# A change to a kernel

A Trainium2 kernel in raw Bass. Each change is traced through the code before it is run; then its result is given, and at the end why.

## The inputs

From the reference program:

~~~python
D_MODEL = 1024
BATCH = 1
SEQ = 512
DEPTH = 1
HEAD_DIM = 64
ROPE_THETA = 10000.0
NORM_EPS = 1e-6
NEG = -1e30
NSA_HEADS = 12
NSA_KV_GROUPS = 3
NSA_HPG = NSA_HEADS // NSA_KV_GROUPS
CMP_BLOCK = 32
CMP_STRIDE = 16
CMP_HIDDEN = 256
SLC_BLOCK = 64
SLC_TOPK = 16
WIN_SIZE = 512
SLC_Q_BLOCK = 64
WIN_Q_BLOCK = 128
DIL_PAIRS = ((128, 1), (512, 4), (2048, 16))
DIL_GROUPS = len(DIL_PAIRS)
DIL_HPG = 4
DIL_HEADS = DIL_GROUPS * DIL_HPG
DIL_NKEYS = max(w // d + 1 for w, d in DIL_PAIRS)
DIL_Q_BLOCK = 128
D_FF = 4 * D_MODEL
Q_A_COLS = NSA_HEADS * HEAD_DIM
KV_A_COLS = NSA_KV_GROUPS * HEAD_DIM
GATE_A_COLS = 3 * NSA_HEADS
QKV_B_COLS = DIL_HEADS * HEAD_DIM
IN_SIZES = (Q_A_COLS, KV_A_COLS, KV_A_COLS, KV_A_COLS, KV_A_COLS, KV_A_COLS, KV_A_COLS,
            GATE_A_COLS, QKV_B_COLS, QKV_B_COLS, QKV_B_COLS, D_MODEL, D_MODEL)
IN_COLS = sum(IN_SIZES)
SPLIT_POINTS = tuple(int(c) for c in np.cumsum(IN_SIZES)[:-1])
DEPTH_2 = 2
DIFF_HEADS = 4
SB_HEADS = 8
def setup_inputs(seed=0):
    out = dict(first_inputs(seed))
    for name, value in second_inputs(seed + 1).items():
        if name != "x":
            out[name + "_2"] = value
    return out
def setup_inputs(seed=0):
    import zlib
    import numpy as np
    out = dict(_drawn_inputs(seed))
    spreads = {}
    factors = {'norm1_g': 8.0,
     'q_norm_a': 8.0,
     'k_norm_cmp': 8.0,
     'k_norm_slc': 8.0,
     'k_norm_win': 8.0,
     'cmp_k_pos': 4.713,
     'q_norm_b': 8.0,
     'k_norm_b': 8.0,
     'norm2_g': 2.931,
     'norm_attn_2': 4.731,
     'b_gate_2': 8.0,
     'diff_lambda_2': 5.814,
     'diff_subln_2': 29.142,
     'norm_ffn_2': 4.293,
     'norm_final_2': 7.961}
    for name, (base, spread) in spreads.items():
        noise = np.random.default_rng([zlib.crc32(name.encode()), seed]).standard_normal(out[name].shape)
        drawn = base * np.exp(spread * noise) if base else spread * noise
        out[name] = __import__('jax').numpy.asarray(drawn.astype(out[name].dtype))
    for name, factor in factors.items():
        out[name] = (out[name] * factor).astype(out[name].dtype)
    return out
~~~

## The kernel

This version passes the check below. Parts that the changes do not touch are left out, as marked.

~~~python
from contextlib import ExitStack
import concourse.bass as bass
from concourse import mybir
F32 = mybir.dt.float32
F32R = mybir.dt.float32r
BF16 = mybir.dt.bfloat16
ALU = mybir.AluOpType
ACT = mybir.ActivationFunctionType
AX_X = mybir.AxisListType.X
P = 128
S = 512
D = 1024
QT = S // P
KT = D // P
HD = 64
HALF = HD // 2
# ... lines 17 to 23 stand in the diff
CMP_N, CMP_PAD, CMP_STRIDE, CMP_LEN = 31, 32, 16, 32
CMP_HID = 256
DIL_GROUPS, DIL_HPG = 3, 4
BLK = 4
RAW_RING, SPLIT_RING = 2, 3
# ... lines 29 to 31 left out
N_MASK = 7
# ... lines 33 to 35 left out
M_ALL = N_MASK * P + QT * CMP_PAD
class Block:
    def __init__(self, pieces, split=True):
        self.pieces, self.split = pieces, split
        self.kts = max(p[5] + p[2] for p in pieces)
        self.width = max(p[6] + p[4] for p in pieces)
class Panel:
    def __init__(self, blocks, width, kts=None, rope=None, turn=False, twice=False, query=False, dest=None, tile0=0,
                 col=0, src=None, up=False, group=0, tiles=0, split_at=None):
        self.blocks, self.width, self.kts = blocks, width, kts
        self.rope, self.turn, self.twice, self.query = rope, turn, twice, query
        self.dest, self.tile0, self.col, self.src = dest, tile0, col, src
# ... lines 48 to 52 left out
        at, ps = 0, []
# ... lines 54 to 58 left out
    return Panel(blocks, at, kts=kts, **what)
def make_plan():
    w = "w_in"
    qa, kc, ks, vs, kw, vw, gn = 0, 768, 1152, 1344, 1536, 1728, 1920
# ... lines 63 to 66 left out
            panel([(w, qa, 512)], rope=G_QA, dest="qa", tile0=0, query=True),
            panel([(w, qa + 512, 256)], rope=G_QA, dest="qa", tile0=4, query=True),
            panel([(w, ks, 192)], rope=G_KS, dest="ks", tile0=0, twice=True),
            panel([(w, kw, 192)], rope=G_KW, dest="kw", tile0=0, twice=True),
# ... lines 71 to 115 left out
    for kind, panels, how in first + layer:
# ... lines 117 to 130 left out
def attention_units(who):
    units, sets = [], 0
    for i in range(QT):
# ... lines 134 to 146 stand in the diff
                for g in range(DIL_GROUPS):
                    for hh in range(2):
                        j0 = max(0, i - 1) if g == 0 else 0
                        off, own = ((BAND, CAUSAL), (MOD4, MOD4C), (MOD16, MOD16C))[g]
                        units.append(dict(i=i, h=g * DIL_HPG + h0 + hh, br=g, set=sets, slot=g * 2 + hh, size=6, vd=HD,
                                          head0=h0, width=(i + 1 - j0) * P, j0=j0, nj=i + 1 - j0,
                                          masks=[((j - j0) * P, own if j == i else off) for j in range(j0, i + 1)]))
                sets += 1
        if who == "diff":
            for h0 in range(0, 4, 2):
                for hh in range(2):
                    for c in range(2):
                        units.append(dict(i=i, h=(h0 + hh) * 2 + c, br=c, set=sets, slot=hh * 2 + c, size=4, vd=P,
                                          head0=h0, width=w, j0=0, nj=i + 1, masks=diag))
                sets += 1
        if who == "stick":
            for h in range(8):
# ... lines 164 to 169 stand in the diff
    stages = first + layer
    blocks, n_split, n_direct = [], 0, 0
    layer_block0 = None
    for n, (kind, panels, how) in enumerate(stages):
# ... lines 174 to 184 left out
        last = n == len(first) - 1 or n == len(stages) - 1 or stages[n + 1][0] == "compress"
# ... lines 186 to 188 left out
    def adds(stage):
        kind, panels, how = stage
# ... lines 191 to 205 left out
        if kind == "attend":
            units, sets = attention_units(how["who"])
            n = len(units)
            a.update(scores=n, probs=n, probs_turned=n, pT_act=n // 2, pT_dve=n // 2, outs=n, combined=sets)
            if how["who"] == "stick":
# ... lines 211 to 216 stand in the diff
                a.update(lam_dots=1, lam_exps=1)
        if kind == "subln":
            a.update(squares=1, mean=1, root=1, roped=1)
# ... lines 220 to 230 left out
        a.update(split_blocks=spl)
# ... lines 232 to 235 left out
    for n, st in enumerate(stages):
# ... lines 237 to 241 left out
    def value(st, name, n, loop):
        v = st[2]["base"].get(name, 0) + n
        return v if loop is None else v + loop * per_layer[name]
    with ExitStack() as ctx:
        def sb(name, shape, dt=F32, scope=ctx):
            return scope.enter_context(nc.sbuf_tensor(name, shape, dt))
# ... lines 248 to 255 left out
        masks = sb("masks", [P, M_ALL], BF16)
        ident_b = sb("ident_b", [P, P], BF16)
        gains = sb("gains", [P, 6, HD])
        gcos, gsin = sb("gcos", [P, QT, HD]), sb("gsin", [P, QT, HD])
        small = sb("small", [P, 192])
# ... lines 261 to 263 left out
        pos_col = sb("pos_col", [P, 2, 16])
        w2_sb = sb("w2_sb", [P, 2, 2, HD])
        lam_in = sb("lam_in", [P, 4 * HD])
        lam_init = sb("lam_init", [P, 2])
# ... lines 268 to 273 stand in the diff
            stage_s, stage_t = sb("stage_s", [P, QT, BANK], F32, r), sb("stage_t", [P, QT, BANK], F32, r)
            stage_u = sb("stage_u", [P, QT, BANK], F32, r)
        with ExitStack() as r:
# ... lines 277 to 287 stand in the diff
            stick_after = sb("stick_after", [P, 2, BANK], F32, r)
        sb("mid_space", [P, 2 * KT * S])
        dest = {}
        with ExitStack() as r:
# ... lines 292 to 298 stand in the diff
                                       sb("hid_h", [P, 2, 192], F32, r2))
                cmp_b = sb("cmp_b", [P, 2, 2], F32, r2)
                kc_n, kc_t = sb("kc_n", [P, HD], F32, r2), sb("kc_t", [P, HD], F32, r2)
                kc_u = sb("kc_u", [P, 2 * HD], F32, r2)
            with ExitStack() as r2:
                y_nsa = sb("y_nsa", [P, QT, 768], F32, r2)
        with ExitStack() as r:
            dest["qb"], dest["kb"] = sb("q_dil", [P, 6, S], F32, r), sb("k_dil", [P, 6, S], F32, r)
            v_dil = sb("v_dil", [P, QT, 768], F32, r)
# ... lines 308 to 320 stand in the diff
        with ExitStack() as r:
            gate_T = sb("gate_T", [P, 16, S], F32, r)
            part_a, part_b = sb("part_a", [P, 2, S], F32, r), sb("part_b", [P, 2, S], F32, r)
# ... lines 324 to 328 left out
        ps = [ctx.enter_context(nc.psum_tensor(f"bank{b}", [P, BANK], F32)) for b in range(8)]
# ... lines 330 to 334 left out
        setup = sem("setup")
# ... lines 336 to 342 stand in the diff
        stored = sem("stored")
        block = ctx.enter_context(nc.Block())
        def staging(st):
            return dict(nsa=(stage_s, stage_t, stage_u), dil=stage_dil, diff=(stage_s, stage_t, stage_u),
# ... lines 347 to 363 left out
        class Splitter:
            def __init__(self, eng, which):
                self.eng, self.which, self.next = eng, which, 0
            def upto(self, st, n, loop):
                while self.next < min(n, st[2]["spl_ahead"]):
# ... lines 369 to 371 left out
                    if self.which == "hi":
                        self.eng.wait_ge(landed[b.raw % RAW_RING], landing(b, loop))
                        if b.spl >= SPLIT_RING:
                            self.eng.wait_ge(products, of_blocks(b.spl - SPLIT_RING + 1, 4, loop))
                        nc.scalar.activation(w_hi[:, slot, 0:n_el], raw[:, b.raw % RAW_RING, 0:n_el],
                                             ACT.Copy).then_inc(w_hi_ready, 1)
                    else:
                        self.eng.wait_ge(w_hi_ready, of_blocks(b.spl + 1, 1, loop))
# ... lines 380 to 396 left out
        def bufs(who):
            return dict(nsa=nsa_bufs, dil=dil_bufs, diff=two_bufs, stick=two_bufs)[who]
# ... lines 399 to 411 stand in the diff
            def loads(bs, loop):
# ... lines 413 to 429 left out
        def _(act):
            spl = Splitter(act, "hi")
            def norm(st, loop):
                for i in range(QT):
                    if i:
                        act.wait_ge(sm["squares"], value(st, "squares", i, loop))
                    nc.scalar.activation(square_junk[:, :], x_sb[:, i, :], ACT.Square,
                                         accum_out=small[:, i:i + 1]).then_inc(sm["squares"], 1)
# ... lines 438 to 444 left out
            def proj(st, loop):
# ... lines 446 to 462 left out
                for k, p in enumerate(panels):
# ... lines 464 to 470 left out
                    for i in range(QT):
# ... lines 472 to 479 left out
                        elif p.twice and not roped:
# ... lines 481 to 483 left out
                            ins = nc.scalar.activation(pair[:, :, 1, :], heads, ACT.Copy)
                        else:
                            to = stage_s if roped else stage_u
                            scale = HD ** -0.5 if p.query and not (roped and p.rope >= 0) else 1.0
                            ins = nc.scalar.activation(to[:, i, 0:p.width], b[:, 0:p.width], ACT.Copy, scale=scale)
                        ins.then_inc(sm["staged"], 1)
# ... lines 490 to 503 left out
            def compress(st, loop):
                for kv in range(2):
# ... lines 506 to 517 stand in the diff
                probs, pT, parts = bufs(who)
# ... lines 519 to 525 stand in the diff
                        src = ps[s % 4][:, 0:W]
                        if s >= 4:
                            act.wait_ge(sm["probs_turned"], value(st, "probs_turned", s - 3, loop))
                        if who == "stick":
                            if s >= 2:
                                act.wait_ge(sm["stick_scan"], value(st, "stick_scan", s - 1, loop))
                            act.wait_ge(sm["scores"], value(st, "scores", s + 1, loop))
# ... lines 533 to 538 stand in the diff
                            act.wait_ge(sm["negmax"], value(st, "negmax", s + 1, loop))
                            nc.scalar.activation(probs[:, s % 4, 0:W], src, ACT.Exp,
# ... lines 541 to 551 stand in the diff
                act.wait_ge(sm["mean"], value(st, "mean", 1, loop))
                nc.scalar.activation(small[:, 16:32], small[:, 16:32], ACT.Sqrt).then_inc(sm["root"], 1)
            def gates(st, loop):
                for k, p in enumerate(st[1]):
                    spl.upto(st, last_block(p) + SPLIT_RING, loop)
                    for q in range(4):
                        act.wait_ge(products, bank_count(p, q, loop))
                        t = 4 * k + q
                        nc.scalar.activation(gate_T[:, t, :], ps[bank_set(k) + q][:, :], ACT.Sigmoid,
                                             bias=bgate[:, t:t + 1] if st[2]["bias"] else 0.0
                                             ).then_inc(sm["gated"], 1)
            def mix(st, loop):
                for k, p in enumerate(st[1]):
                    spl.upto(st, last_block(p) + SPLIT_RING, loop)
                    for q in range(2):
                        t = 2 * k + q
                        act.wait_ge(sm["mixed"], value(st, "mixed", t + 1, loop))
                        nc.scalar.activation(h_hi[:, t, :], part_a[:, t % 2, :],
                                             ACT.Copy).then_inc(sm["split_hi"], 1)
            def add(st, loop):
# ... lines 572 to 627 left out
        def _(pool):
# ... lines 629 to 717 left out
            pool.dma_start(g_final[:, :], A["norm_final_2"].unsqueeze(0).to_broadcast([P, D])).then_inc(consts_in, 16)
        @block.vector
        def _(dve):
# ... lines 721 to 728 left out
            def norm(st, loop):
                dve.wait_ge(sm["squares"], value(st, "squares", QT, loop))
                nc.vector.tensor_scalar(small[:, 4:8], small[:, 0:4], 1.0 / D, EPS, ALU.mult,
                                        ALU.add).then_inc(sm["mean"], 1)
                dve.wait_ge(sm["root"], value(st, "root", 1, loop))
                nc.vector.reciprocal(small[:, 0:4], small[:, 4:8])
                dve.drain()
# ... lines 736 to 738 left out
            def proj(st, loop):
                stage_s, stage_t, stage_u = staging(st)
# ... lines 741 to 746 stand in the diff
                    if p.rope is None:
# ... lines 748 to 755 left out
                    if p.rope != now:
# ... lines 757 to 770 left out
                        dve.drain()
# ... lines 772 to 805 left out
            def compress(st, loop):
# ... lines 807 to 827 left out
                dve.drain()
                nc.vector.tensor_tensor(kc_t[n, :], kc_n[n, :], kc_n[n, :], ALU.mult)
                dve.drain()
                nc.vector.tensor_reduce(small[n, 0:1], kc_t[n, :], AX_X, ALU.add)
                dve.drain()
                nc.vector.tensor_scalar(small[n, 1:2], small[n, 0:1], 1.0 / HD, EPS, ALU.mult,
                                        ALU.add).then_inc(sm["mean"], 1)
                dve.wait_ge(sm["root"], value(st, "root", 1, loop))
                nc.vector.reciprocal(small[n, 2:3], small[n, 1:2])
                dve.drain()
                nc.vector.scalar_tensor_tensor(kc_n[n, :], kc_n[n, :], small[n, 2:3], gains[n, G_KC, :], ALU.mult,
                                               ALU.mult)
                dve.drain()
# ... lines 841 to 843 left out
                dve.drain()
                nc.vector.tensor_tensor(kc_n[n, :], kc_n[n, :], tables[n, C_COSC:C_COSC + HD], ALU.mult)
                dve.drain()
                nc.vector.tensor_tensor(kc_u[n, 0:HD], kc_n[n, :], kc_t[n, :], ALU.add)
                nc.vector.tensor_tensor(kc_u[n, HD:P], kc_n[n, :], kc_t[n, :], ALU.add).then_inc(sm["roped"], 1)
                shut = g_nsa[:, 0, :].rearrange("p (h b) -> p h b", b=3)[:, :, 0]
                nc.vector.tensor_scalar(shut, shut, tables[:, C_VALID:C_VALID + 1], None, ALU.mult)
            def combine(st, loop, who, u, half):
# ... lines 852 to 858 stand in the diff
                    dve.drain()
                    nc.vector.tensor_tensor(small[:, 0:6].rearrange("p (g h) -> p g h", g=3),
                                            small[:, 8:10].unsqueeze(1).to_broadcast([P, 3, 2]),
# ... lines 862 to 878 stand in the diff
                    dve.drain()
                    nc.vector.tensor_reduce(small[:, 30:32], small[:, 24:30].rearrange("p (g h) -> p h g", g=3), AX_X,
                                            ALU.add)
# ... lines 882 to 888 stand in the diff
                    nc.vector.reciprocal(w[:, 0:4], den[:, 0:4])
                    dve.drain()
                    odd = w[:, 1:4:2]
                    nc.vector.tensor_scalar(odd, odd, sub_col[:, 2:3], None, ALU.mult)
                dve.drain()
                cols = n * u["vd"]
                nc.vector.tensor_tensor(parts[:, 0:cols].rearrange("p (n d) -> p n d", n=n),
                                        bank[:, 0:cols].rearrange("p (n d) -> p n d", n=n),
                                        w[:, 0:n].unsqueeze(2).to_broadcast([P, n, u["vd"]]),
                                        ALU.mult).then_inc(sm["combined"], 1)
                dve.drain()
                if who == "diff":
                    pr = parts[:, 0:512].rearrange("p (h c d) -> p h c d", h=2, c=2)
# ... lines 902 to 908 stand in the diff
            def attend(st, loop):
# ... lines 910 to 918 stand in the diff
                    nc.vector.tensor_tensor(prod, lam[:, :, 0, :], lam[:, :, 1, :], ALU.mult)
                    dve.drain()
                    nc.vector.tensor_reduce(small[:, 0:2], prod, AX_X, ALU.add).then_inc(sm["lam_dots"], 1)
                    dve.wait_ge(sm["lam_exps"], value(st, "lam_exps", 1, loop))
                    nc.vector.tensor_tensor(sub_col[:, 3:4], small[:, 3:4], small[:, 2:3], ALU.subtract)
                    dve.drain()
# ... lines 925 to 931 stand in the diff
                        if who == "stick":
                            dve.wait_ge(sm["probs"], value(st, "probs", s + 1, loop))
                            if s >= 2:
                                dve.wait_ge(sm["stick_weights"], value(st, "stick_weights", s - 1, loop))
# ... lines 936 to 952 stand in the diff
                y = y_two[:, :, :].rearrange("p i n -> p (i n)")
                nc.vector.tensor_tensor(sq, y, y, ALU.mult)
                dve.drain()
                nc.vector.tensor_reduce(small[:, 0:16], sq.rearrange("p (n d) -> p n d", d=P), AX_X,
                                        ALU.add).then_inc(sm["squares"], 1)
                dve.drain()
                nc.vector.tensor_scalar(small[:, 16:32], small[:, 0:16], 1.0 / P, EPS, ALU.mult,
                                        ALU.add).then_inc(sm["mean"], 1)
                dve.wait_ge(sm["root"], value(st, "root", 1, loop))
                nc.vector.reciprocal(small[:, 32:48], small[:, 16:32])
                dve.drain()
# ... lines 964 to 1052 left out
        def _(pe):
# ... lines 1054 to 1099 left out
                            pe.wait_ge(sm["turned"], value(st, "turned", tiles - 3, loop))
# ... lines 1101 to 1125 left out
            def compress(st, loop):
                b0 = st[1][0].blocks
                for kv in range(2):
                    if kv:
                        pe.wait_ge(sm["hidden"], value(st, "hidden", 1, loop))
                    for half in range(2):
# ... lines 1132 to 1134 left out
                        for ht in range(2):
                            for k in range(8):
# ... lines 1137 to 1140 left out
                                ins = nc.tensor.matmul(ps[2 + ht][:, 0:1], w[:, k, ht * P:(ht + 1) * P],
                                                       pos_col[:, kv, kt:kt + 1], start=kt == 0, stop=kt == 15)
                        ins.then_inc(direct_used, 1)
                    ins = nc.tensor.matmul(ps[7][0:2, 0:2], ident[:, 0:2], ident[:, 0:2], start=True, stop=True)
                    ins.then_inc(sm["hidden_ps"], 1)
                pe.wait_ge(sm["hidden"], value(st, "hidden", 1, loop))
                for ht in range(2):
                    ins = nc.tensor.matmul(ps[4][0:96, 0:HD], hid_h[:, 0, ht * 96:ht * 96 + 96], w2_sb[:, 0, ht, :],
# ... lines 1149 to 1159 stand in the diff
                                    ident[0:96, 0:96]).then_inc(sm["turned_ps"], 1)
            def operands(who, u):
                i, h, br = u["i"], u["h"], u["br"]
                r = slice(HD * (h % 2), HD * (h % 2) + HD)
                n, kn = slice(i * P, (i + 1) * P), slice(u["j0"] * P, (i + 1) * P)
# ... lines 1165 to 1174 stand in the diff
                            lambda j: v_dil[:, j, h * HD:(h + 1) * HD])
                c = (h // 2) * P if who == "diff" else h * HD
                return dest["dq"][r, h // 2, n], dest["dk"][r, h // 2, kn], lambda j: v_two[:, j, c:c + u["vd"]]
            def attend(st, loop):
# ... lines 1179 to 1198 stand in the diff
                            pe.wait_ge(sm["stick_weights"], value(st, "stick_weights", t + 1, loop))
                        else:
                            pe.wait_ge(sm["probs"], value(st, "probs", t + 1, loop))
                        if t >= 2:
                            if t % 2:
                                pe.wait_ge(sm["pT_dve"], value(st, "pT_dve", t // 2, loop))
# ... lines 1205 to 1231 stand in the diff
                    if k >= 2:
                        pe.wait_ge(sm["gated"], value(st, "gated", 4 * (k - 1), loop))
                    gemm(st, p, bank_set(k), h_hi, h_lo, False, loop)
            def mix(st, loop):
                for k, p in enumerate(st[1]):
                    cut, k_at, base = p.split_at, 0, bank_set(k)
                    if k >= 2:
                        pe.wait_ge(sm["parts"], value(st, "parts", 2 * (k - 1), loop))
                    for b in p.blocks:
                        pe.wait_ge(w_lo_ready, of_blocks(b.spl + 1, 1, loop))
                        slot = b.spl % SPLIT_RING
                        hi, lo = view(w_hi, slot, b), view(w_lo, slot, b)
                        parts = [(0, 0, cut), (2, cut, KT)]
                        parts = [(o, max(a, k_at), min(e, k_at + b.kts), a, e) for o, a, e in parts]
                        parts = [x for x in parts if x[1] < x[2]]
                        for o, ka, kb, a, e in parts:
                            for q in range(2):
# ... lines 1249 to 1257 left out
                                ins.then_inc(products, 4 // (2 * len(parts)))
# ... lines 1259 to 1322 left out
    masks = np.concatenate([np.where(m, 0.0, NEG) for m in seen], 1).astype(np.float32)
# ... lines 1324 to 1326 left out
    return dict(tables=tables, masks=masks, lam_inits=lam)
# ... lines 1328 to 1342 left out
~~~

## The check

Each version is built for the chip and then run in the instruction-level simulator with its race detector on. The run must end, and the outputs must be finite and agree with the reference within bounds. A version can fail by a data race, a semaphore race, a deadlock, NaN or inf, wrong values, a read of memory that it has not written, or a refusal by the build. The simulator fills memory that was never written with NaN and refuses most reads of bytes that still belong to an earlier tile. The race detector takes semaphore waits and drains, with what follows from them, as order. Queue order serves between TensorE's matmuls and transposes, except in the row-tile case below; on another engine it does not order a compute instruction's write after an earlier compute instruction's read, whatever the distance. It also counts as data races, when nothing orders them, two engines on one PSUM bank and 32-partition quadrant, reads included; two matmuls from different row tiles of one tiling mode into one bank and quadrant; and two Pool instructions in which different Q7 cores both read or both write the same 16 partitions, the cores being counted from each operand's start partition. A wait on an engine's compute instruction covers its earlier compute instructions. Most reads of SBUF or PSUM bytes last written under another tensor's name are refused, padding included.

## Change 1, to the kernel above

~~~diff
--- before.py
+++ after.py
@@ -17,7 +17,8 @@
 EPS = 1e-6
 BANK = 512
 NEG = -1e30
-FF1 = 4 * D
+CMP_HEADS = 4
+LAG_TURN, LAG_OUT = 3, 5
 FF2 = 2816
 LAYERS = 2
 NSA_HEADS, NSA_GROUPS = 12, 3
@@ -134,13 +135,15 @@
         w = (i + 1) * P
         diag = [(i * P, CAUSAL)]
         if who == "nsa":
-            for h0 in range(0, NSA_HEADS, 2):
-                for br in range(3):
-                    for hh in range(2):
-                        h = h0 + hh
-                        units.append(dict(i=i, h=h, br=br, set=sets, slot=br * 2 + hh, size=6, vd=HD, head0=h0,
-                                          width=CMP_PAD if br == 0 else w, j0=0, nj=1 if br == 0 else i + 1,
-                                          masks=[(0, N_MASK + i)] if br == 0 else diag))
+            for h0 in range(0, NSA_HEADS, CMP_HEADS):
+                units.append(dict(i=i, h=h0, br=0, set=sets, slot=0, size=CMP_HEADS, vd=HD, head0=h0, cmp=True,
+                                  width=P, j0=0, nj=1))
+                sets += 1
+            for h0 in range(0, NSA_HEADS, 4):
+                for br in range(2):
+                    for hh in range(4):
+                        units.append(dict(i=i, h=h0 + hh, br=br, set=sets, slot=br * 4 + hh, size=8, vd=HD, head0=h0,
+                                          width=w, j0=0, nj=i + 1, masks=diag))
                 sets += 1
         if who == "dil":
             for h0 in range(0, DIL_HPG, 2):
@@ -164,6 +167,9 @@
                 units.append(dict(i=i, h=h, br=0, set=sets, slot=h, size=8, vd=HD, head0=0,
                                   width=w, j0=0, nj=i + 1, masks=[(i * P, STRICT)]))
             sets += 1
+    for s, u in enumerate(units):
+        u.setdefault("cmp", False)
+        u["ends_set"] = s == len(units) - 1 or units[s + 1]["set"] != u["set"]
     return units, sets
 def build(nc, A, out):
     first, layer = make_plan()
@@ -211,6 +217,8 @@
                 a.update(stick_scan=n, stick_weights=n)
             else:
                 a.update(negmax=n)
+            if how["who"] == "nsa":
+                a.update(cmp_den=3 * QT)
             if how["who"] == "dil":
                 a.update(lse_gap=sets, lse_exp=sets)
             if how["who"] == "diff":
@@ -268,6 +276,8 @@
         negmax_t = sb("negmax_t", [P, 2, 8])
         den_t = sb("den_t", [P, 2, 8])
         ident = tables[:, C_ID:C_ID + P]
+        def four(t):
+            return [t[:, n, :] for n in range(4)]
         with ExitStack() as r:
             m_hi, m_lo = sb("m_hi", [P, KT, S], F32R, r), sb("m_lo", [P, KT, S], F32R, r)
         with ExitStack() as r:
@@ -277,11 +287,14 @@
             h_nat = sb("h_nat", [P, QT, D], F32, r)
             square_junk = sb("square_junk", [P, D], F32, r)
         with ExitStack() as r:
-            nsa_bufs = (sb("nsa_probs", [P, 4, BANK], F32, r), sb("nsa_pT", [P, 2, BANK], F32, r),
+            nsa_bufs = (sb("nsa_probs", [P, 4, BANK], F32, r), four(sb("nsa_pT", [P, 4, BANK], F32, r)),
                         sb("nsa_parts", [P, 512], F32, r))
+            cmp_x = sb("cmp_x", [P, BANK], F32, r)
         with ExitStack() as r:
             sb("m_hi_six", [P, 6, S], F32, r)
             dil_pT = sb("dil_pT", [P, 2, BANK], F32, r)
+            sb("m_lo_six", [P, 6, S], F32, r)
+            dil_pT2 = sb("dil_pT2", [P, 2, BANK], F32, r)
         with ExitStack() as r:
             sb("m_hi_first", [P, 4, S], F32, r)
             stick_rem = sb("stick_rem", [P, 2, BANK], F32, r)
@@ -292,7 +305,7 @@
             dest["qa"], dest["ks"], dest["kw"] = (sb("q_nsa", [P, 6, S], F32, r), sb("k_slc", [P, 3, S], F32, r),
                                                   sb("k_win", [P, 3, S], F32, r))
             v_nsa, g_nsa = sb("v_nsa", [P, QT, 384], F32, r), sb("g_nsa", [P, QT, 36], F32, r)
-            kc_T, vc = sb("kc_T", [P, 96], F32, r), sb("vc", [CMP_PAD, 3, HD], F32, r)
+            kc_T, vc = sb("kc_T", [P, 3, 2, CMP_PAD], F32, r), sb("vc", [P, 3, CMP_HEADS, HD], F32, r)
             with ExitStack() as r2:
                 cmp_in = sb("cmp_in", [P, 6, S + 16], F32, r2)
                 hid_z, hid_s, hid_h = (sb("hid_z", [P, 192], F32, r2), sb("hid_s", [P, 192], F32, r2),
@@ -308,13 +321,13 @@
             with ExitStack() as r2:
                 stage_dil = tuple(sb(f"stage_dil_{n}", [P, QT, 256], F32, r2) for n in "stu")
             with ExitStack() as r2:
-                dil_bufs = (sb("dil_probs", [P, 4, BANK], F32, r2), dil_pT,
+                dil_bufs = (sb("dil_probs", [P, 4, BANK], F32, r2), [dil_pT[:, 0, :], dil_pT[:, 1, :], dil_pT2[:, 0, :], dil_pT2[:, 1, :]],
                             sb("dil_parts", [P, 512], F32, r2))
                 y_dil = sb("y_dil", [P, QT, 256], F32, r2)
         with ExitStack() as r:
             dest["dq"], dest["dk"] = sb("q_two", [P, 4, S], F32, r), sb("k_two", [P, 4, S], F32, r)
             v_two = sb("v_two", [P, QT, 512], F32, r)
-            two_bufs = (sb("two_probs", [P, 4, BANK], F32, r), sb("two_pT", [P, 2, BANK], F32, r),
+            two_bufs = (sb("two_probs", [P, 4, BANK], F32, r), four(sb("two_pT", [P, 4, BANK], F32, r)),
                         sb("two_parts", [P, 512], F32, r))
             y_two = sb("y_two", [P, QT, 512], F32, r)
             stage_two = two_bufs[0]
@@ -336,7 +349,7 @@
         names = ("squares mean root scaled turned_ps turned split_hi split_lo staged crossed roped hidden_ps hidden "
                  "gate_arg gate_sig cmp_ps cmp_v cmp_bias scores probs probs_turned pT_act pT_dve outs combined "
                  "stick_scan stick_weights negmax lse_gap lse_exp lam_dots lam_exps gated parts mixed added "
-                 "acted out_ready").split()
+                 "acted out_ready cmp_den").split()
         sm = {n: sem(n) for n in names}
         sm["stage_end"] = stage_end
         sm["direct_used"] = direct_used
@@ -399,13 +412,10 @@
         def evac(eng, st, loop, units, t, pT, copy, args, name):
             u = units[t]
             eng.wait_ge(sm["probs_turned"], value(st, "probs_turned", t + 1, loop))
-            if t >= 2:
-                eng.wait_ge(sm["outs"], value(st, "outs", t - 1, loop))
-            if u["width"] == CMP_PAD:
-                o, i = pT[0:CMP_PAD, t % 2, 0:P], ps[4 + t % 2][0:CMP_PAD, 0:P]
-            else:
-                o, i = pT[:, t % 2, 0:u["nj"] * P], ps[4 + t % 2][:, 0:u["nj"] * P]
-            copy(o, i, *args).then_inc(sm[name], 1)
+            if t >= 4:
+                eng.wait_ge(sm["outs"], value(st, "outs", t - 3, loop))
+            n = slice(0, u["nj"] * P)
+            copy(pT[t % 4][:, n], ps[4 + t % 2][:, n], *args).then_inc(sm[name], 1)
         @block.sync
         def _(sp):
             sp.dma_start(x_sb[:, :, :], A["x"][0].rearrange("(i p) n -> p i n", p=P)).then_inc(x_in, 16)
@@ -506,12 +516,19 @@
                     act.wait_ge(sm["gate_arg"], value(st, "gate_arg", kv + 1, loop))
                     nc.scalar.activation(hid_s[:, :], hid_s[:, :], ACT.Sigmoid).then_inc(sm["gate_sig"], 1)
                 act.wait_ge(sm["cmp_ps"], value(st, "cmp_ps", 2, loop))
-                nc.scalar.activation(vc[:, :, :], ps[5][0:CMP_PAD, 0:192].rearrange("p (g d) -> p g d", g=3),
-                                     ACT.Copy).then_inc(sm["cmp_v"], 1)
+                for n in range(CMP_HEADS):
+                    r = slice(n * CMP_PAD, (n + 1) * CMP_PAD)
+                    ins = nc.scalar.activation(vc[r, :, n, :], ps[5][r, 0:192].rearrange("p (g d) -> p g d", g=3),
+                                               ACT.Copy)
+                ins.then_inc(sm["cmp_v"], 1)
                 act.wait_ge(sm["mean"], value(st, "mean", 1, loop))
                 nc.scalar.activation(small[0:96, 1:2], small[0:96, 1:2], ACT.Sqrt).then_inc(sm["root"], 1)
                 act.wait_ge(sm["turned_ps"], value(st, "turned_ps", 1, loop))
-                nc.scalar.activation(kc_T[:, :], ps[6][:, 0:96], ACT.Copy).then_inc(sm["turned"], 1)
+                for n in range(2):
+                    r = slice(n * HD, (n + 1) * HD)
+                    ins = nc.scalar.activation(kc_T[r, :, n, :],
+                                               ps[6][r, 0:96].rearrange("p (g c) -> p g c", g=3), ACT.Copy)
+                ins.then_inc(sm["turned"], 1)
             def attend(st, loop):
                 who = st[2]["who"]
                 units, sets = attention_units(who)
@@ -519,7 +536,7 @@
                 if who == "diff":
                     act.wait_ge(sm["lam_dots"], value(st, "lam_dots", 1, loop))
                     nc.scalar.activation(small[:, 2:4], small[:, 0:2], ACT.Exp).then_inc(sm["lam_exps"], 1)
-                for s in range(len(units) + 4):
+                for s in range(len(units) + LAG_OUT):
                     if s < len(units):
                         u = units[s]
                         W, o = u["width"], u["set"]
@@ -533,6 +550,9 @@
                             nc.scalar.activation(probs[:, s % 4, 0:W], src, ACT.Sigmoid)
                             nc.scalar.activation(stick_rem[:, s % 2, 0:W], src, ACT.Sigmoid,
                                                  scale=-1.0).then_inc(sm["probs"], 1)
+                        elif u["cmp"]:
+                            act.wait_ge(sm["negmax"], value(st, "negmax", s + 1, loop))
+                            nc.scalar.activation(probs[:, s % 4, 0:W], cmp_x[:, 0:W], ACT.Exp).then_inc(sm["probs"], 1)
                         else:
                             if u["slot"] == 0 and o >= 2:
                                 act.wait_ge(sm["combined"], value(st, "combined", o - 1, loop))
@@ -541,11 +561,11 @@
                                                  bias=negmax_t[:, o % 2, u["slot"]:u["slot"] + 1],
                                                  accum_out=den_t[:, o % 2, u["slot"]:u["slot"] + 1]
                                                  ).then_inc(sm["probs"], 1)
-                    t = s - 2
+                    t = s - LAG_TURN
                     if 0 <= t < len(units) and t % 2 == 0:
                         evac(act, st, loop, units, t, pT, nc.scalar.activation, (ACT.Copy,), "pT_act")
-                    if who == "dil" and s >= 3 and s - 3 < len(units) and units[s - 3]["slot"] == 5:
-                        o = units[s - 3]["set"]
+                    if who == "dil" and s >= 2 and s - 2 < len(units) and units[s - 2]["ends_set"]:
+                        o = units[s - 2]["set"]
                         act.wait_ge(sm["lse_gap"], value(st, "lse_gap", o + 1, loop))
                         nc.scalar.activation(small[:, 0:6], small[:, 0:6], ACT.Exp).then_inc(sm["lse_exp"], 1)
             def subln(st, loop):
@@ -741,6 +761,8 @@
                 n_root, n_rope, staged, tiles, now, prev = 0, 0, 0, 0, None, None
                 if st is first[1]:
                     nc.vector.memset(cmp_in[:, :, S - 1:S + 16], 0.0)
+                    nc.vector.memset(kc_T[:, :, :, :], 0.0)
+                    nc.vector.memset(vc[:, :, :, :], 0.0)
                 for k, p in enumerate(st[1]):
                     spl.upto(st, last_block(p) + SPLIT_RING, loop)
                     staged += QT
@@ -852,7 +874,7 @@
                 o, i, h0, n = u["set"], u["i"], u["head0"], u["size"]
                 probs, pT, parts = bufs(who)
                 bank, den, nm = ps[6 + o % 2], den_t[:, o % 2, :], negmax_t[:, o % 2, :]
-                w = small[:, 16:22]
+                w = small[:, 16:24]
                 if who == "dil" and half == 0:
                     nc.vector.tensor_reduce(small[:, 8:10], nm[:, 0:6].rearrange("p (g h) -> p h g", g=3), AX_X,
                                             ALU.min)
@@ -862,17 +884,25 @@
                                             nm[:, 0:6].rearrange("p (g h) -> p g h", g=3),
                                             ALU.subtract).then_inc(sm["lse_gap"], 1)
                     return
-                dve.wait_ge(sm["outs"], value(st, "outs", u["last"] + 1, loop))
+                dve.wait_ge(sm["outs"], value(st, "outs", u["at"] + 1, loop))
                 if who == "stick":
                     nc.vector.tensor_copy(y_two[:, i, :], bank[:, :]).then_inc(sm["combined"], 1)
                     return
                 if who == "nsa":
-                    nc.vector.reciprocal(small[:, 10:16], den[:, 0:6])
+                    gate = g_nsa[:, i, :].rearrange("p (h b) -> p b h", b=3)
+                    nc.vector.reciprocal(small[:, 8:8 + n], den[:, 0:n])
                     dve.drain()
-                    nc.vector.tensor_tensor(w.rearrange("p (b h) -> p b h", b=3),
-                                            small[:, 10:16].rearrange("p (b h) -> p b h", b=3),
-                                            g_nsa[:, i, 3 * h0:3 * h0 + 6].rearrange("p (h b) -> p b h", b=3),
-                                            ALU.mult)
+                    if u["cmp"]:
+                        nc.vector.tensor_tensor(w[:, 0:n], small[:, 8:8 + n], gate[:, 0, h0:h0 + n], ALU.mult)
+                        dve.drain()
+                        nc.vector.tensor_tensor(y_nsa[:, i, h0 * HD:(h0 + n) * HD].rearrange("p (n d) -> p n d", n=n),
+                                                bank[:, 0:n * HD].rearrange("p (n d) -> p n d", n=n),
+                                                w[:, 0:n].unsqueeze(2).to_broadcast([P, n, HD]),
+                                                ALU.mult).then_inc(sm["combined"], 1)
+                        return
+                    nc.vector.tensor_tensor(w.rearrange("p (b h) -> p b h", b=2),
+                                            small[:, 8:16].rearrange("p (b h) -> p b h", b=2),
+                                            gate[:, 1:3, h0:h0 + 4], ALU.mult)
                 if who == "dil":
                     dve.wait_ge(sm["lse_exp"], value(st, "lse_exp", o + 1, loop))
                     nc.vector.tensor_tensor(small[:, 24:30], small[:, 0:6], den[:, 0:6], ALU.mult)
@@ -882,7 +912,7 @@
                     dve.drain()
                     nc.vector.reciprocal(small[:, 32:34], small[:, 30:32])
                     dve.drain()
-                    nc.vector.tensor_tensor(w.rearrange("p (g h) -> p g h", g=3),
+                    nc.vector.tensor_tensor(w[:, 0:6].rearrange("p (g h) -> p g h", g=3),
                                             small[:, 0:6].rearrange("p (g h) -> p g h", g=3),
                                             small[:, 32:34].unsqueeze(1).to_broadcast([P, 3, 2]), ALU.mult)
                 if who == "diff":
@@ -902,7 +932,13 @@
                     nc.vector.tensor_tensor(y_two[:, i, h0 * P:(h0 + 2) * P].rearrange("p (h d) -> p h d", h=2),
                                             pr[:, :, 0, :], pr[:, :, 1, :], ALU.add)
                     return
-                y = (y_nsa if who == "nsa" else y_dil)[:, i, h0 * HD:(h0 + 2) * HD]
+                if who == "nsa":
+                    y = y_nsa[:, i, h0 * HD:(h0 + 4) * HD]
+                    for br in range(2):
+                        nc.vector.tensor_tensor(y, y, parts[:, 256 * br:256 * br + 256], ALU.add)
+                        dve.drain()
+                    return
+                y = y_dil[:, i, h0 * HD:(h0 + 2) * HD]
                 nc.vector.tensor_tensor(y, parts[:, 0:128], parts[:, 128:256], ALU.add)
                 dve.drain()
                 nc.vector.tensor_tensor(y, y, parts[:, 256:384], ALU.add)
@@ -910,9 +946,8 @@
                 who = st[2]["who"]
                 units, sets = attention_units(who)
                 pT = bufs(who)[1]
-                last = {u["set"]: s for s, u in enumerate(units)}
-                for u in units:
-                    u["last"] = last[u["set"]]
+                for s, u in enumerate(units):
+                    u["at"] = s
                 if who == "diff":
                     lam = lam_in[:, :].rearrange("p (a b d) -> p a b d", a=2, b=2)
                     prod = bufs(who)[2][:, 0:2 * HD].rearrange("p (a d) -> p a d", a=2)
@@ -925,7 +960,7 @@
                     nc.vector.tensor_tensor(sub_col[:, 2:3], sub_col[:, 3:4], lam_init[:, 0:1], ALU.subtract)
                     nc.vector.tensor_tensor(sub_col[:, 1:2], sub_col[:, 0:1], lam_init[:, 1:2], ALU.mult)
                     dve.drain()
-                for s in range(len(units) + 5):
+                for s in range(len(units) + LAG_OUT + 1):
                     if s < len(units):
                         u = units[s]
                         W, o = u["width"], u["set"]
@@ -936,17 +971,35 @@
                             rem = stick_rem[:, s % 2, 0:W][:, ::-1]
                             nc.vector.tensor_tensor_scan(stick_after[:, s % 2, 0:W][:, ::-1], rem, rem, 1.0,
                                                          ALU.mult, ALU.min).then_inc(sm["stick_scan"], 1)
+                        elif u["cmp"]:
+                            dve.wait_ge(sm["scores"], value(st, "scores", s + 1, loop))
+                            if o >= 2:
+                                dve.wait_ge(sm["probs"], value(st, "probs", s, loop))
+                            maps = ps[s % 4][:, 0:W].rearrange("p (h c) -> p h c", c=CMP_PAD)
+                            nm = negmax_t[:, o % 2, 0:CMP_HEADS]
+                            nc.vector.tensor_reduce(nm, maps, AX_X, ALU.max, negate=True)
+                            dve.drain()
+                            nc.vector.tensor_tensor(cmp_x[:, 0:W].rearrange("p (h c) -> p h c", c=CMP_PAD), maps,
+                                                    nm.unsqueeze(2).to_broadcast([P, CMP_HEADS, CMP_PAD]),
+                                                    ALU.add).then_inc(sm["negmax"], 1)
                         else:
                             dve.wait_ge(sm["scores"], value(st, "scores", s + 1, loop))
                             nc.vector.tensor_reduce(negmax_t[:, o % 2, u["slot"]:u["slot"] + 1], ps[s % 4][:, 0:W],
                                                     AX_X, ALU.max, negate=True).then_inc(sm["negmax"], 1)
-                    t = s - 2
+                    if 1 <= s <= len(units) and units[s - 1]["cmp"]:
+                        u = units[s - 1]
+                        dve.wait_ge(sm["probs"], value(st, "probs", s, loop))
+                        nc.vector.tensor_reduce(den_t[:, u["set"] % 2, 0:CMP_HEADS],
+                                                bufs(who)[0][:, (s - 1) % 4, 0:u["width"]].rearrange(
+                                                    "p (h c) -> p h c", c=CMP_PAD), AX_X,
+                                                ALU.add).then_inc(sm["cmp_den"], 1)
+                    t = s - LAG_TURN
                     if 0 <= t < len(units) and t % 2 == 1:
                         evac(dve, st, loop, units, t, pT, nc.vector.tensor_copy, (), "pT_dve")
-                    if who == "dil" and 0 <= s - 2 < len(units) and units[s - 2]["slot"] == 5:
-                        combine(st, loop, who, units[s - 2], 0)
-                    c = s - 4
-                    if 0 <= c < len(units) and c == units[c]["last"]:
+                    if who == "dil" and 0 <= s - 1 < len(units) and units[s - 1]["ends_set"]:
+                        combine(st, loop, who, units[s - 1], 0)
+                    c = s - LAG_OUT - 1
+                    if 0 <= c < len(units) and units[c]["ends_set"]:
                         combine(st, loop, who, units[c], 1)
             def subln(st, loop):
                 sq = bufs("diff")[0][:, :, :].rearrange("p a b -> p (a b)")
@@ -1149,11 +1202,12 @@
                                            start=ht == 0, stop=ht == 1)
                 ins.then_inc(sm["cmp_ps"], 1)
                 pe.wait_ge(sm["hidden"], value(st, "hidden", 2, loop))
-                for g in range(3):
-                    for ht in range(2):
-                        ins = nc.tensor.matmul(ps[5][0:CMP_PAD, g * HD:(g + 1) * HD],
-                                               hid_h[:, 1, ht * 96 + g * 32:ht * 96 + g * 32 + 32], w2_sb[:, 1, ht, :],
-                                               start=ht == 0, stop=ht == 1)
+                for copy in range(CMP_HEADS):
+                    for g in range(3):
+                        for ht in range(2):
+                            ins = nc.tensor.matmul(ps[5][copy * CMP_PAD:(copy + 1) * CMP_PAD, g * HD:(g + 1) * HD],
+                                                   hid_h[:, 1, ht * 96 + g * 32:ht * 96 + g * 32 + 32],
+                                                   w2_sb[:, 1, ht, :], start=ht == 0, stop=ht == 1)
                 ins.then_inc(sm["cmp_ps"], 1)
                 pe.wait_ge(sm["roped"], value(st, "roped", 1, loop))
                 nc.tensor.transpose(ps[6][:, 0:96], kc_u[0:96, :],
@@ -1165,10 +1219,8 @@
                 if who == "nsa":
                     g = h // (NSA_HEADS // NSA_GROUPS)
                     q = dest["qa"][r, h // 2, n]
-                    if br == 0:
-                        return q, kc_T[r, g * CMP_PAD:(g + 1) * CMP_PAD], lambda j: vc[:, g, :]
-                    k = dest["ks" if br == 1 else "kw"][r, g, kn]
-                    c = 192 * (br - 1) + g * HD
+                    k = dest["ks" if br == 0 else "kw"][r, g, kn]
+                    c = 192 * br + g * HD
                     return q, k, lambda j: v_nsa[:, j, c:c + HD]
                 if who == "dil":
                     return (dest["qb"][r, h // 2, n], dest["kb"][r, h // 2, kn],
@@ -1179,20 +1231,30 @@
                 who = st[2]["who"]
                 units, sets = attention_units(who)
                 probs, pT, _ = bufs(who)
-                for s in range(len(units) + 3):
+                for s in range(len(units) + LAG_OUT):
                     if s < len(units):
                         u = units[s]
-                        q, k, _v = operands(who, u)
                         if s >= 4:
                             pe.wait_ge(sm["probs"], value(st, "probs", s - 3, loop))
-                        nc.tensor.matmul(ps[s % 4][:, 0:u["width"]], q, k, start=True, stop=False)
-                        for n, (c, m) in enumerate(u["masks"]):
-                            wdt = CMP_PAD if m >= N_MASK else P
-                            m0 = m * P if m < N_MASK else N_MASK * P + (m - N_MASK) * CMP_PAD
-                            ins = nc.tensor.matmul(ps[s % 4][:, c:c + wdt], ident_b[:, :], masks[:, m0:m0 + wdt],
-                                                   start=False, stop=n == len(u["masks"]) - 1)
+                        if u["cmp"]:
+                            m0 = N_MASK * P + u["i"] * CMP_PAD
+                            nc.tensor.matmul(ps[s % 4][:, 0:u["width"]].rearrange("p (h c) -> p h c", c=CMP_PAD),
+                                             ident_b[:, :], masks[:, m0:m0 + CMP_PAD].unsqueeze(1).to_broadcast(
+                                                 [P, CMP_HEADS, CMP_PAD]), start=True, stop=False)
+                            for n in range(CMP_HEADS // 2):
+                                ins = nc.tensor.matmul(ps[s % 4][:, 2 * n * CMP_PAD:2 * (n + 1) * CMP_PAD],
+                                                       dest["qa"][:, u["h"] // 2 + n, u["i"] * P:(u["i"] + 1) * P],
+                                                       kc_T[:, u["h"] // CMP_HEADS, :, :].rearrange("p a c -> p (a c)"),
+                                                       start=False, stop=n == CMP_HEADS // 2 - 1)
+                        else:
+                            q, k, _v = operands(who, u)
+                            nc.tensor.matmul(ps[s % 4][:, 0:u["width"]], q, k, start=True, stop=False)
+                            for n, (c, m) in enumerate(u["masks"]):
+                                ins = nc.tensor.matmul(ps[s % 4][:, c:c + P], ident_b[:, :],
+                                                       masks[:, m * P:(m + 1) * P],
+                                                       start=False, stop=n == len(u["masks"]) - 1)
                         ins.then_inc(sm["scores"], 1)
-                    t = s - 2
+                    t = s - LAG_TURN
                     if 0 <= t < len(units):
                         u = units[t]
                         if who == "stick":
@@ -1205,27 +1267,30 @@
                             else:
                                 pe.wait_ge(sm["pT_act"], value(st, "pT_act", t // 2, loop))
                         for j in range(u["nj"]):
-                            if u["width"] == CMP_PAD:
-                                ins = nc.tensor.transpose(ps[4 + t % 2][0:CMP_PAD, 0:P], probs[:, t % 4, 0:CMP_PAD],
-                                                          ident)
-                            else:
-                                ins = nc.tensor.transpose(ps[4 + t % 2][:, j * P:(j + 1) * P],
-                                                          probs[:, t % 4, j * P:(j + 1) * P], ident)
+                            ins = nc.tensor.transpose(ps[4 + t % 2][:, j * P:(j + 1) * P],
+                                                      probs[:, t % 4, j * P:(j + 1) * P], ident)
                         ins.then_inc(sm["probs_turned"], 1)
-                    v = s - 3
+                    v = s - LAG_OUT
                     if 0 <= v < len(units):
                         u = units[v]
-                        values = operands(who, u)[2]
+                        if u["cmp"]:
+                            pe.wait_ge(sm["cmp_den"], value(st, "cmp_den", u["i"] * 3 + u["h"] // CMP_HEADS + 1, loop))
                         if v % 2:
                             pe.wait_ge(sm["pT_dve"], value(st, "pT_dve", v // 2 + 1, loop))
                         else:
                             pe.wait_ge(sm["pT_act"], value(st, "pT_act", v // 2 + 1, loop))
                         if u["slot"] == 0 and u["set"] >= 2:
                             pe.wait_ge(sm["combined"], value(st, "combined", u["set"] - 1, loop))
-                        o = ps[6 + u["set"] % 2][:, u["slot"] * u["vd"]:(u["slot"] + 1) * u["vd"]]
-                        for j in range(u["nj"]):
-                            l = pT[0:CMP_PAD, v % 2, 0:P] if u["width"] == CMP_PAD else pT[:, v % 2, j * P:(j + 1) * P]
-                            ins = nc.tensor.matmul(o, l, values(u["j0"] + j), start=j == 0, stop=j == u["nj"] - 1)
+                        if u["cmp"]:
+                            ins = nc.tensor.matmul(ps[6 + u["set"] % 2][:, 0:CMP_HEADS * HD], pT[v % 4][:, 0:P],
+                                                   vc[:, u["h"] // CMP_HEADS, :, :].rearrange("p h d -> p (h d)"),
+                                                   start=True, stop=True)
+                        else:
+                            values = operands(who, u)[2]
+                            o = ps[6 + u["set"] % 2][:, u["slot"] * u["vd"]:(u["slot"] + 1) * u["vd"]]
+                            for j in range(u["nj"]):
+                                ins = nc.tensor.matmul(o, pT[v % 4][:, j * P:(j + 1) * P], values(u["j0"] + j),
+                                                       start=j == 0, stop=j == u["nj"] - 1)
                         ins.then_inc(sm["outs"], 1)
             def gates(st, loop):
                 for k, p in enumerate(st[1]):
~~~

### Trace

1. The hunks, in order.
- Constants: `CMP_HEADS = 4`, `LAG_TURN, LAG_OUT = 3, 5`.
- `attention_units`: nsa gets three one-unit cmp sets, then three eight-unit sets, per query tile; `ends_set` is added.
- Counts: `cmp_den=3 * QT`.
- SBUF: pT grows to four slots, `cmp_x` [P, 512] and `dil_pT2` are new, `kc_T` is [P,3,2,32] and `vc` is [P,3,4,64].
- `evac`: pT slot t%4, `outs` wait t-3, source banks 4 and 5.
- ACT compress: four copies into `vc`, two into `kc_T`. ACT attend: a cmp Exp from `cmp_x`, new lags.
- DVE proj: memsets of `kc_T` and `vc`. DVE combine: a cmp path, a different y sum. DVE attend: a cmp max and subtract into `cmp_x`, a den reduce with `cmp_den`, new lags.
- PE compress: four value copies in bank 5. PE attend: a packed cmp score, transposes at lag 3, outputs at lag 5.

2. Unit list for nsa, i=0. Units 0, 1, 2 are cmp with sets 0, 1, 2. Units 3..10 are set 3, slots 0..7. Units 11..18 are set 4, and 19..26 are set 5. Per i there are 27 units, so 108 in all; `pT_act` and `pT_dve` at n // 2 = 54 match. There are 24 sets and 12 cmp units, and `cmp_den` is 12. The counts agree.

3. Space. `nsa_bufs` plus `cmp_x` take 8192+8192+2048+2048 = 20480 bytes, beside a 32768-byte `m_hi`/`m_lo` region. The dil pieces take 12288+4096+12288+4096 = 32768, equal to it. `two_pT` grows by 4096, `kc_T` by 384 and `vc` by 2304 bytes. The whole total cannot be formed because allocations are left out.

4. Compress. Are all bytes of `vc` and `kc_T` written? The memsets cover them in full. ACT then writes block n of 32 partitions at head n, so `vc` is block diagonal. PE writes `ps[5][copy * CMP_PAD:...]` at partitions 0, 32, 64 and 96, legal column-tile starts, and each group is closed before the next opens. The `kc_T` halves sit on partitions 0-63 in slot 0 and 64-127 in slot 1, so a 128-row contraction with two heads of q gives 64 score columns. Closed.

5. Packed scores. The mask matmul starts the bank with output [128, 4, 32] and a broadcast moving operand of 128 columns. Two matmuls with `start=False` add on columns 0:64 and 64:128. By the Trainium skill on PSUM, the first sets the bits of those columns and the later two accumulate. The two unfinished parts share one group in effect, with no second clear. The DVE subtract has one PSUM input (`maps`) and one SBUF input. Closed.

6. `cmp_x` has one slot. Who orders its reuse? DVE writes it in unit s and increments `negmax`. ACT waits `negmax` s+1 and reads `cmp_x[:, 0:W]` in the Exp, incrementing `probs`. The next DVE write needs `probs` s. The guard is `if o >= 2: dve.wait_ge(sm["probs"], value(st, "probs", s, loop))`.
- s=0, o=0: no earlier read exists in this attend.
- s=1, o=1: the guard is false. DVE waits only `scores` 2, then does the reduce, the drain and the write of `cmp_x`.
- s=2, o=2: waits `probs` 2, so the reads of units 0 and 1 are covered.

7. Does `scores` 2 imply that ACT has read `cmp_x` for unit 0? Before its score matmuls PE waits for `probs` only with `if s >= 4`, so the scores of units 0 to 3 go out without it. The matmuls of unit 1 write bank 1, which carries nothing from ACT's Exp of unit 0. The DVE wait for `probs` 1 stands in the den block, `if 1 <= s <= len(units) and units[s - 1]["cmp"]`, which comes after the cmp block in trip s=1. `dve.drain()` orders only DVE. So ACT's read for unit 0 and DVE's write for unit 1 cover the same 128 columns on two engines, and no wait orders them. That is an unordered write after read on every schedule. Later tiles start at set 6 and above, so the guard holds there.

8. ACT at s=3. Unit 3 has o=3 and slot 0: `act.wait_ge(sm["combined"], value(st, "combined", o - 1, loop))` wants two combined sets. Set 0 is combined by DVE at s=6 and set 1 at s=7, each after an `outs` wait. `outs` 1 comes from PE at s=5, after `pT_act` 1. That increment is ACT's evac of t=0, which stands in ACT's trip s=3, after the `combined` wait. The ring is ACT `combined` 2, DVE `outs` 1, PE `pT_act` 1, ACT. Can another combine supply the count? Each set increments `combined` once, and none precedes set 0 in this stage. The ring does not open: a certain deadlock.

9. Is it reached before or after step 7's pair? The ring needs ACT at trip 3. ACT gets there after the Exps of units 1 and 2, which wait for `negmax` 2 and 3, increments made by the DVE writes of `cmp_x` for units 1 and 2. So the unordered pair has already executed before anything stops.

10. den slots. Set 0's sums go to `den_t[:, 0, 0:4]` at s=1 and set 2's go to the same bytes at s=3, while set 0 is combined at s=6. Nothing holds the reduce back, so set 0 would be normalised by set 2's sums if the run got that far. This is a third fault, of values, met later than both.

11. Other places. pT slot t%4 is guarded by `outs` t-3, which covers unit t-4. Transposes into banks 4 and 5 wait for the evac of t-2. The dil combine half 0 moves to s-1 and its ACT part to s-2, and `lse_gap` is produced one trip before it is wanted. `w` widened to 16:24 overlaps 24:30 nowhere. These close.

12. Ranking. Three faults stand: the unordered `cmp_x` reuse at s=1, the ring at ACT s=3, and the overwritten den. The first is certain from the waits and its accesses come before the ring forms, so a detector that checks accesses as they occur reports it first. If the report came only after a finished run, the deadlock would be what shows. The forecast is a data race on `cmp_x`, with the deadlock as the next candidate.

Verdict before the run: it fails with a data race (chance of passing: 2 in 100).

### Result

The version failed with a data race.

~~~text
RaceCondition: Single-core race (core 0)
WRITE(cmp_x) without proper synchronization with prior op READ(cmp_x) which is Activation instruction #108, but this WRITE is only synchronized with Activation instructions through #107.
Prior Instruction I-1085 : ACT Activation wait:S[negmax]>=1 out=[dt.float32@nsa_probs_set:[[2048, 128], [1, 128]]] in=[dt.float32@cmp_x_set:[[512, 128], [1, 128]], 0, 1, 0] func=ActivationFunctionType.Exp  update:S[probs]++1
Current Instruction I-4872 : DVE TensorTensor out=[dt.float32@cmp_x_set:[[512, 128], [1, 128]]] in=[dt.float32@bank1_set:[[512, 128], [1, 128]], dt.float32@negmax_t_set+8:[[16, 128], [1, 4], [0, 32]]] op=AluOpType.add  update:S[negmax]++1
~~~

## Trying a fix

Step 7 found it: I-4872's `cmp_x` write for unit 1 lacks a wait for I-1085's read; Activation is synchronized through #107, not #108. Guard by unit, not set. Steps 8 and 10 also need separate compressed denominators and an earlier `combined` count; the earlier dil reduction needs a drain.

~~~diff
--- before.py
+++ after.py
@@ -555,6 +555,7 @@
                             nc.scalar.activation(probs[:, s % 4, 0:W], cmp_x[:, 0:W], ACT.Exp).then_inc(sm["probs"], 1)
                         else:
-                            if u["slot"] == 0 and o >= 2:
-                                act.wait_ge(sm["combined"], value(st, "combined", o - 1, loop))
+                            freed = o - (3 if units[s - 1]["cmp"] else 1)
+                            if u["slot"] == 0 and freed > 0:
+                                act.wait_ge(sm["combined"], value(st, "combined", freed, loop))
                             act.wait_ge(sm["negmax"], value(st, "negmax", s + 1, loop))
                             nc.scalar.activation(probs[:, s % 4, 0:W], src, ACT.Exp,
@@ -877,4 +878,5 @@
                 w = small[:, 16:24]
                 if who == "dil" and half == 0:
+                    dve.drain()
                     nc.vector.tensor_reduce(small[:, 8:10], nm[:, 0:6].rearrange("p (g h) -> p h g", g=3), AX_X,
                                             ALU.min)
@@ -891,4 +893,6 @@
                 if who == "nsa":
                     gate = g_nsa[:, i, :].rearrange("p (h b) -> p b h", b=3)
+                    if u["cmp"]:
+                        den = small[:, 24 + h0:24 + h0 + n]
                     nc.vector.reciprocal(small[:, 8:8 + n], den[:, 0:n])
                     dve.drain()
@@ -974,5 +978,5 @@
                         elif u["cmp"]:
                             dve.wait_ge(sm["scores"], value(st, "scores", s + 1, loop))
-                            if o >= 2:
+                            if s:
                                 dve.wait_ge(sm["probs"], value(st, "probs", s, loop))
                             maps = ps[s % 4][:, 0:W].rearrange("p (h c) -> p h c", c=CMP_PAD)
@@ -990,5 +994,5 @@
                         u = units[s - 1]
                         dve.wait_ge(sm["probs"], value(st, "probs", s, loop))
-                        nc.vector.tensor_reduce(den_t[:, u["set"] % 2, 0:CMP_HEADS],
+                        nc.vector.tensor_reduce(small[:, 24 + u["h"]:24 + u["h"] + CMP_HEADS],
                                                 bufs(who)[0][:, (s - 1) % 4, 0:u["width"]].rearrange(
                                                     "p (h c) -> p h c", c=CMP_PAD), AX_X,
~~~

Unit 1 now waits for unit 0's Exp. Sums in `small` columns 24 to 35 survive until combined, so set 3 needs only the previous tile's sets and the ring opens. The drain orders the last dil maximum before its reader. No SBUF is added. The remaining risk is a left-out use of those columns, or another ordering fault in the longer pipeline; passing is more likely than failing. Chance of passing: 77 in 100.

The patched version passed the check.

The pass confirms the five hunks together: the run ends, with no race on `cmp_x` and right values. It does not prove the `dve.drain()`, the `small` columns or the `freed` count singly, and the patched version was not run on a chip. The patch cures the fault. It gives up one overlap: at s=1 the maximum now waits for unit 0's Exp, though only the `cmp_x` write needs that.

## Why change 1 failed

The rule comes from the checker: queue order on one engine orders nothing on another, so a write needs a wait that covers the other engine's earlier read, placed before the write. Before the change no `cmp_x` existed. The Exp read its score bank directly, and PE's wait for `probs` s-3 protected that bank.

A chip would be exposed too: the Trainium skill says engines run independently unless a semaphore joins them, so a late Exp could read the next group's scores. That harm was not run.

The trace in hindsight. Step 7 decided it, and step 6 had found the guard off at s=1.

Step 11 is false for dil, "These close". Half 0 now runs one trip after the set's last unit. For unit 5, DVE's evac waits `probs_turned` 4, which does not cover unit 5's reduce, number 6, and no drain precedes the read of `nm`. The patched version adds `dve.drain()` there. That failure was not run. Step 12's count of three faults therefore leaves this one out.

The ring of step 8 and the overwritten `den_t` of step 10 stand in the code but were not run as failures. In the patched version a plain set that follows a cmp unit waits for `combined` o-3, which for set 3 is no wait, and cmp sums go to `small[:, 24 + u["h"]:...]`.

The result settles step 12's doubt: the race is reported ahead of the deadlock.

To carry over. When a buffer slot is reused between two engines under a guard such as `if o >= 2`, check each reuse at the trips where the guard is off, and check that the covering wait stands before the write, not after it.
